# Reworked tail of the expert loop: load order around the last experts, a split last down-projection, and the final-norm sums

A Trainium2 kernel in Tile, reviewed for correctness before it was run.

## The reference

~~~python
import math
import jax, jax.numpy as jnp
from jax import lax
import numpy as np
D_MODEL = 1024
BATCH = 1
SEQ = 256
DEPTH = 1
CTX_LEN = 256
GRID_W = 64
F_GROUPS = 4
F_GROUP_DIM = 128
F_DIM = F_GROUPS * F_GROUP_DIM
NQK_HEADS = 4
NV_HEADS = 8
DK = 128
DV = 128
QK_DIM = NQK_HEADS * DK
V_DIM = NV_HEADS * DV
QKV_DIM = 2 * QK_DIM + V_DIM
CONV_K = 3
CHUNK = 64
BETA_OFF = QKV_DIM
A_OFF = BETA_OFF + 2 * NV_HEADS
GDN_IN_COLS = A_OFF + 2 * NV_HEADS
Z_OFF = GDN_IN_COLS
F_OFF = Z_OFF + V_DIM
GA_OFF = F_OFF + F_DIM
GB_OFF = GA_OFF + D_MODEL
IN_COLS = GB_OFF + D_MODEL
N_EXPERTS = 32
TOP_K = 4
D_EXPERT = D_MODEL
SWIGLU_ALPHA = 1.702
SWIGLU_LIMIT = 7.0
MOE_BLOCK = 128
EPS = 1e-6
kernel_name = 'hybrid_fnet_gdn_moe_dit_block'
def rmsnorm(x, g):
    xf = x.astype(jnp.float32)
    y = xf * lax.rsqrt(jnp.mean(xf * xf, axis=-1, keepdims=True) + EPS)
    return (y * g.astype(jnp.float32)).astype(x.dtype)
def modulate(h, shift, scale):
    return h * (1.0 + scale) + shift
def l2norm(t):
    t = t.astype(jnp.float32)
    return t * lax.rsqrt(jnp.sum(t * t, axis=-1, keepdims=True) + EPS)
def short_conv_grid(t, w, rows):
    B, L, C = t.shape
    y = lax.conv_general_dilated(t.reshape(B, rows, GRID_W, C), w[:, :, None, :], (1, 1), 'SAME',
                                 dimension_numbers=('NHWC', 'HWIO', 'NHWC'), feature_group_count=C)
    return y.reshape(B, L, C)
def short_conv_seq(t, w):
    C = t.shape[-1]
    return lax.conv_general_dilated(t, w[CONV_K // 2][:, None, :], (1,), 'SAME',
                                    dimension_numbers=('NWC', 'WIO', 'NWC'), feature_group_count=C)
def gdn_inputs(p, conv_w, rows):
    B, L, _ = p.shape
    qkv = p[..., :QKV_DIM]
    qkv = jax.nn.silu(short_conv_grid(qkv, conv_w, rows) if rows is not None else short_conv_seq(qkv, conv_w))
    rep = NV_HEADS // NQK_HEADS
    q = jnp.repeat(l2norm(qkv[..., :QK_DIM].reshape(B, L, NQK_HEADS, DK)) * DK ** -0.5, rep, axis=2)
    k = jnp.repeat(l2norm(qkv[..., QK_DIM:2 * QK_DIM].reshape(B, L, NQK_HEADS, DK)), rep, axis=2)
    v = qkv[..., 2 * QK_DIM:].reshape(B, L, NV_HEADS, DV)
    beta = jax.nn.sigmoid(p[..., BETA_OFF:A_OFF].astype(jnp.float32)).reshape(B, L, 2, NV_HEADS)
    a_raw = p[..., A_OFF:GDN_IN_COLS].astype(jnp.float32).reshape(B, L, 2, NV_HEADS)
    return q, k, v, a_raw, beta
def chunk_gated_delta(q, k, v, log_g, beta, s0):
    B, L, H, _ = q.shape
    n = L // CHUNK
    f32 = jnp.float32
    def blocks(t):
        t = t.astype(f32).reshape((B, n, CHUNK, H) + t.shape[3:])
        return jnp.moveaxis(t, 3, 1)
    qc, kc, vc, bc = blocks(q), blocks(k), blocks(v), blocks(beta)
    gc = jnp.cumsum(blocks(log_g), axis=-1)
    incl = jnp.tril(jnp.ones((CHUNK, CHUNK), bool))
    strict = jnp.tril(jnp.ones((CHUNK, CHUNK), bool), -1)
    decay = jnp.exp(jnp.where(incl, gc[..., :, None] - gc[..., None, :], -jnp.inf))
    kk = jnp.einsum('bhnid,bhnjd->bhnij', kc, kc)
    lower = jnp.where(strict, bc[..., :, None] * kk * decay, 0.0)
    rhs = jnp.concatenate([bc[..., None] * vc, (bc * jnp.exp(gc))[..., None] * kc], axis=-1)
    sol = lax.linalg.triangular_solve(jnp.eye(CHUNK, dtype=f32) + lower, rhs,
                                      left_side=True, lower=True, unit_diagonal=True)
    u_new, w = sol[..., :DV], sol[..., DV:]
    qk = jnp.einsum('bhnid,bhnjd->bhnij', qc, kc) * decay
    q_dec = qc * jnp.exp(gc)[..., None]
    g_end = gc[..., -1]
    k_dec = kc * jnp.exp(g_end[..., None] - gc)[..., None]
    def step(S, xs):
        u_c, w_c, qk_c, qd_c, kd_c, ge_c = xs
        u = u_c - jnp.einsum('bhck,bhkv->bhcv', w_c, S)
        o = jnp.einsum('bhck,bhkv->bhcv', qd_c, S) + jnp.einsum('bhij,bhjv->bhiv', qk_c, u)
        S = jnp.exp(ge_c)[..., None, None] * S + jnp.einsum('bhck,bhcv->bhkv', kd_c, u)
        return S, o
    xs = tuple(jnp.moveaxis(t, 2, 0) for t in (u_new, w, qk, q_dec, k_dec, g_end))
    s_fin, o = lax.scan(step, s0.astype(f32), xs)
    o = jnp.moveaxis(jnp.moveaxis(o, 0, 2), 1, 3).reshape(B, L, H, DV)
    return o, s_fin
def gdn_bidir(q, k, v, a_raw, beta, a_log, dt_bias, s0_f, s0_b):
    log_g = -jnp.exp(a_log.astype(jnp.float32)) * jax.nn.softplus(a_raw + dt_bias.astype(jnp.float32))
    o_f, s_f = chunk_gated_delta(q, k, v, log_g[:, :, 0], beta[:, :, 0], s0_f)
    flip = lambda t: jnp.flip(t, axis=1)
    o_b, s_b = chunk_gated_delta(flip(q), flip(k), flip(v), flip(log_g[:, :, 1]), flip(beta[:, :, 1]), s0_b)
    return o_f + flip(o_b), s_f, s_b
def fourier_mix(f):
    B, L, _ = f.shape
    fg = f.astype(jnp.float32).reshape(B, L, F_GROUPS, F_GROUP_DIM)
    return jnp.fft.fftn(fg, axes=(1, 3), norm='ortho').real.reshape(B, L, F_DIM).astype(f.dtype)
def merge_branches(p, o, gdn_norm_g, w_fourier_out, w_gdn_out, w_merge_out):
    B, L, _ = p.shape
    z = p[..., Z_OFF:F_OFF].astype(jnp.float32).reshape(B, L, NV_HEADS, DV)
    yb = o * lax.rsqrt(jnp.mean(o * o, axis=-1, keepdims=True) + EPS) * gdn_norm_g.astype(jnp.float32) * jax.nn.silu(z)
    yb = yb.reshape(B, L, V_DIM).astype(p.dtype) @ w_gdn_out
    ya = fourier_mix(p[..., F_OFF:GA_OFF]) @ w_fourier_out
    ga = jax.nn.sigmoid(p[..., GA_OFF:GB_OFF])
    gb = jax.nn.sigmoid(p[..., GB_OFF:IN_COLS])
    return (ga * ya + gb * yb) @ w_merge_out
def moe_ffn(h, w_router, b_router, w_gate, b_gate, w_up, b_up, w_down, b_down):
    N, D = h.shape
    logits = h.astype(jnp.float32) @ w_router.astype(jnp.float32) + b_router.astype(jnp.float32)
    top_val, top_idx = lax.top_k(logits, TOP_K)
    top_w = jax.nn.softmax(top_val, axis=-1)
    flat_e = top_idx.reshape(-1)
    flat_tok = jnp.repeat(jnp.arange(N, dtype=jnp.int32), TOP_K)
    order = jnp.argsort(flat_e)
    e_sorted = flat_e[order]
    counts = jnp.bincount(flat_e, length=N_EXPERTS)
    padded = (counts + MOE_BLOCK - 1) // MOE_BLOCK * MOE_BLOCK
    pad_end = jnp.cumsum(padded)
    pad_start = pad_end - padded
    grp_start = jnp.cumsum(counts) - counts
    dest = pad_start[e_sorted] + jnp.arange(N * TOP_K, dtype=jnp.int32) - grp_start[e_sorted]
    n_blocks = -(-(N * TOP_K + N_EXPERTS * (MOE_BLOCK - 1)) // MOE_BLOCK)
    n_slots = n_blocks * MOE_BLOCK
    slot_tok = jnp.full((n_slots,), N, jnp.int32).at[dest].set(flat_tok[order])
    slot_w = jnp.zeros((n_slots,), jnp.float32).at[dest].set(top_w.reshape(-1)[order])
    block_e = jnp.minimum(jnp.searchsorted(pad_end, jnp.arange(n_blocks, dtype=jnp.int32) * MOE_BLOCK, side='right'),
                          N_EXPERTS - 1)
    h_pad = jnp.concatenate([h, jnp.zeros((1, D), h.dtype)], axis=0)
    xb = h_pad[slot_tok].reshape(n_blocks, MOE_BLOCK, D)
    def expert_block(args):
        xe, e = args
        gate = jnp.minimum(xe @ w_gate[e] + b_gate[e], SWIGLU_LIMIT)
        up = jnp.clip(xe @ w_up[e] + b_up[e], -SWIGLU_LIMIT, SWIGLU_LIMIT)
        act = (up + 1.0) * gate * jax.nn.sigmoid(SWIGLU_ALPHA * gate)
        return act @ w_down[e] + b_down[e]
    yb = lax.map(expert_block, (xb, block_e)).reshape(n_slots, D)
    out = jnp.zeros((N + 1, D), jnp.float32).at[slot_tok].add(yb.astype(jnp.float32) * slot_w[:, None])
    return out[:N].astype(h.dtype)
def setup_inputs(seed: int = 0) -> dict:
    key = jax.random.key(seed)
    ks = jax.random.split(key, 32)
    D = D_MODEL
    nrm = lambda k, shape, s: jax.random.normal(k, shape, jnp.float32) * s
    dt = jnp.exp(jax.random.uniform(ks[11], (DEPTH, 2, NV_HEADS), jnp.float32, math.log(1e-3), math.log(1e-1)))
    return {
        'x': nrm(ks[0], (BATCH, SEQ, D), 1.0),
        'c': nrm(ks[1], (BATCH, D), 1.0),
        'ctx': nrm(ks[2], (BATCH, CTX_LEN, D), 1.0),
        'c_ctx': nrm(ks[3], (D,), 1.0),
        'w_mod': nrm(ks[4], (DEPTH, D, 6 * D), 0.5 * D ** -0.5),
        'b_mod': nrm(ks[5], (DEPTH, 6 * D), 0.02),
        'norm1_g': 1.0 + nrm(ks[6], (DEPTH, D), 0.05),
        'norm2_g': 1.0 + nrm(ks[7], (DEPTH, D), 0.05),
        'w_in': nrm(ks[8], (DEPTH, D, IN_COLS), D ** -0.5),
        'conv_w': nrm(ks[9], (DEPTH, CONV_K, CONV_K, QKV_DIM), 1.0 / CONV_K),
        'a_log': jnp.log(jax.random.uniform(ks[10], (DEPTH, 2, NV_HEADS), jnp.float32, 1.0, 16.0)),
        'dt_bias': dt + jnp.log(-jnp.expm1(-dt)),
        'gdn_norm_g': 1.0 + nrm(ks[12], (DEPTH, DV), 0.05),
        'w_fourier_out': nrm(ks[13], (DEPTH, F_DIM, D), F_DIM ** -0.5),
        'w_gdn_out': nrm(ks[14], (DEPTH, V_DIM, D), V_DIM ** -0.5),
        'w_merge_out': nrm(ks[15], (DEPTH, D, D), D ** -0.5),
        'w_router': nrm(ks[16], (DEPTH, D, N_EXPERTS), D ** -0.5),
        'b_router': nrm(ks[17], (DEPTH, N_EXPERTS), 0.01),
        'w_gate': nrm(ks[18], (DEPTH, N_EXPERTS, D, D_EXPERT), D ** -0.5),
        'b_gate': nrm(ks[19], (DEPTH, N_EXPERTS, D_EXPERT), 0.01),
        'w_up': nrm(ks[20], (DEPTH, N_EXPERTS, D, D_EXPERT), D ** -0.5),
        'b_up': nrm(ks[21], (DEPTH, N_EXPERTS, D_EXPERT), 0.01),
        'w_down': nrm(ks[22], (DEPTH, N_EXPERTS, D_EXPERT, D), D_EXPERT ** -0.5),
        'b_down': nrm(ks[23], (DEPTH, N_EXPERTS, D), 0.01),
        'final_norm_g': 1.0 + nrm(ks[24], (D,), 0.05),
    }
def reference(x, c, ctx, c_ctx, w_mod, b_mod, norm1_g, norm2_g, w_in, conv_w, a_log, dt_bias, gdn_norm_g,
              w_fourier_out, w_gdn_out, w_merge_out, w_router, b_router, w_gate, b_gate, w_up, b_up,
              w_down, b_down, final_norm_g):
    B, L, D = x.shape
    rows = L // GRID_W
    h_ctx = ctx
    for l in range(DEPTH):
        last = l == DEPTH - 1
        mod = (jax.nn.silu(c) @ w_mod[l] + b_mod[l])[:, None, :]
        sh1, sc1, g1, sh2, sc2, g2 = jnp.split(mod, 6, axis=-1)
        mod_c = jax.nn.silu(c_ctx) @ w_mod[l] + b_mod[l]
        csh1, csc1, cg1, csh2, csc2, cg2 = jnp.split(mod_c, 6)
        u_ctx = modulate(rmsnorm(h_ctx, norm1_g[l]), csh1, csc1)
        p_ctx = u_ctx @ (w_in[l][:, :GDN_IN_COLS] if last else w_in[l])
        q, k, v, a_raw, beta = gdn_inputs(p_ctx, conv_w[l], None)
        zero = jnp.zeros((B, NV_HEADS, DK, DV), jnp.float32)
        o_ctx, s_f, s_b = gdn_bidir(q, k, v, a_raw, beta, a_log[l], dt_bias[l], zero, zero)
        u = modulate(rmsnorm(x, norm1_g[l]), sh1, sc1)
        p = u @ w_in[l]
        q, k, v, a_raw, beta = gdn_inputs(p, conv_w[l], rows)
        o, _, _ = gdn_bidir(q, k, v, a_raw, beta, a_log[l], dt_bias[l], s_f, s_b)
        x = x + g1 * merge_branches(p, o, gdn_norm_g[l], w_fourier_out[l], w_gdn_out[l], w_merge_out[l])
        h2 = modulate(rmsnorm(x, norm2_g[l]), sh2, sc2)
        x = x + g2 * moe_ffn(h2.reshape(B * L, D), w_router[l], b_router[l], w_gate[l], b_gate[l],
                             w_up[l], b_up[l], w_down[l], b_down[l]).reshape(B, L, D)
        if not last:
            h_ctx = h_ctx + cg1 * merge_branches(p_ctx, o_ctx, gdn_norm_g[l], w_fourier_out[l], w_gdn_out[l], w_merge_out[l])
            hc2 = modulate(rmsnorm(h_ctx, norm2_g[l]), csh2, csc2)
            n_ctx = h_ctx.shape[1]
            h_ctx = h_ctx + cg2 * moe_ffn(hc2.reshape(B * n_ctx, D), w_router[l], b_router[l], w_gate[l], b_gate[l],
                                          w_up[l], b_up[l], w_down[l], b_down[l]).reshape(B, n_ctx, D)
    return rmsnorm(x, final_norm_g)
_drawn_inputs = setup_inputs
def setup_inputs(seed=0):
    import zlib
    import numpy as np
    out = dict(_drawn_inputs(seed))
    spreads = {}
    factors = {'ctx': 4.506,
     'c_ctx': 5.917,
     'norm1_g': 3.125,
     'gdn_norm_g': 6.589,
     'b_router': 40.194,
     'b_gate': 64.0,
     'b_up': 64.0,
     'b_down': 64.0,
     'norm2_g': 6.104}
    for name, (base, spread) in spreads.items():
        noise = np.random.default_rng([zlib.crc32(name.encode()), seed]).standard_normal(out[name].shape)
        drawn = base * np.exp(spread * noise) if base else spread * noise
        out[name] = __import__('jax').numpy.asarray(drawn.astype(out[name].dtype))
    for name, factor in factors.items():
        out[name] = (out[name] * factor).astype(out[name].dtype)
    return out
~~~

## The kernel before

This version passed the check below.

Parts that the change does not touch are left out, as marked.

~~~python
from contextlib import ExitStack
from itertools import chain
import numpy as np
import concourse.bass as bass
import concourse.tile as tile
from concourse import mybir
from concourse._compat import with_exitstack
F32 = mybir.dt.float32
F32R = mybir.dt.float32r
U32 = mybir.dt.uint32
I32 = mybir.dt.int32
AF = mybir.ActivationFunctionType
ALU = mybir.AluOpType
AX = mybir.AxisListType
PSUM = bass.MemoryType.PSUM
D = 1024
EPS = 1e-6
DK = 128
NE = 32
CAP = 64
NOV = 15
NPP = 5
NSG = 3
NPP2 = 3
FT = ((1, 1, 0, 0, 1, 0, 0, 0, 0, 0, 0, 1, 1, 0, 0, 0), 3)
MODB = (0, 2, 0, 1, 1, 3, 1, 0, 2, 2, 2, 2)
EP = 1
FP = 1
AG = ((2, 2), (2, 1))
ZV = (0, 0, 1, 0, 0, 0, 0, 0)
NKR = 2
BP = (1, 2)
EN1 = 'GG'
EN2 = 'VV'
NZ = 1
FS = (1, 1, 1, 1, 1, 1, 2, 3, 1, 3, 3, 3, 3, 2, 0, 2)
KOFF, QOFF, VOFF, BOFF, ZOFF, FOFF, GAOFF, GBOFF = 512, 0, 1024, 2048, 2080, 3104, 3616, 4640
_C = {}
# ... lines 39 to 44 left out
NCST = _o
NKEPT, NEARLY = _C["mle"][0], _C["cl"][0]
# ... lines 47 to 84 left out
def hybrid_block(es: ExitStack, tc: tile.TileContext, cst, x, c, ctx, c_ctx, w_mod, b_mod, norm1_g, norm2_g, w_in,
# ... lines 86 to 88 left out
    V, A, G, PE, SP = nc.vector, nc.scalar, nc.gpsimd, nc.tensor, nc.sync
    mm = PE.matmul
    cp = es.enter_context(tc.tile_pool(name="cp", bufs=1))
    pk = es.enter_context(tc.tile_pool(name="pk", bufs=2))
    pp = es.enter_context(tc.tile_pool(name="pp", bufs=NPP, side="right"))
    t1 = es.enter_context(ExitStack())
    tmp = t1.enter_context(tc.tile_pool(name="tmp", bufs=2))
    ring = es.enter_context(ExitStack())
    sg = ring.enter_context(tc.tile_pool(name="sg", bufs=NSG, side="right"))
    rg = ring.enter_context(tc.tile_pool(name="rg", bufs=3, side="right"))
    ps = t1.enter_context(tc.tile_pool(name="ps", bufs=1, space=PSUM))
    _nb = {"pj": 2, "pf": 2, "sc": 4}
    _tb = {"a": 3, "b": 2, "bv": 2, "rr": 2, "ye": 2, "ff": 3, "mr": 1}
    def P(tag):
        return ps.tile([128, 512], F32, name="ps_" + tag, tag=tag, bufs=_nb[tag])
    def T(tag):
        return tmp.tile([128, 512], F32, name=tag, tag=tag, bufs=_tb[tag])
    def sm(name, *shape):
        return cp.tile([128, *shape], F32, name=name)
    def smt(name, *shape):
        return tmp.tile([128, *shape], F32, name=name, bufs=1)
    def page(name, dtype=F32, tag="sg"):
        return (sg if tag == "sg" else pk).tile([128, 2048], dtype, name=name, tag=tag)
    def pages(name, dtype=F32):
        t_ = pp.tile([128, 4096], dtype, name=name, tag="pp")
        return [t_[:, 0:2048], t_[:, 2048:4096]]
    def load(src, name, tag="sg", t_=None):
        t_ = page(name, tag=tag) if t_ is None else t_
        n = src.shape[1]
# ... lines 118 to 124 left out
    def raw_tile(src):
        r = rg.tile([128, 1024], F32, name="raw", tag="raw", bufs=3)
        last_raw[0] = SP.dma_start(out=r.rearrange("p (k n) -> p k n", k=src.shape[1]), in_=src).ins
        return r
    def wsplit(src, eng, r=None):
        k = src.shape[1]
        r = r or raw_tile(src)
        hi = rg.tile([128, 1024], F32R, name="hi", tag="hi", bufs=3)
        lo = rg.tile([128, 1024], F32R, name="lo", tag="lo", bufs=3)
# ... lines 134 to 234 left out
    dram = es.enter_context(tc.tile_pool(name="dram", bufs=1, space=bass.MemoryType.DRAM))
    mdram = dram.tile([2, 4, 512], F32, name="mdram")
# ... lines 237 to 291 left out
    beta = smt("beta", 4, 16)
    A.activation(beta, ba[:, :, 0:16], AF.Exp, scale=-1.0)
    V.tensor_scalar_add(beta, beta, 1.0)
    V.reciprocal(beta, beta)
# ... lines 296 to 298 left out
    A.activation(e1, zz, AF.Abs)
    A.activation(e1, e1, AF.Exp, scale=-1.0)
    w1 = smt("w1", 4, 16)
    V.tensor_scalar_add(w1, e1, 1.0)
# ... lines 303 to 315 left out
    for d in range(2):
        r = lg[:, :, 8 * d:8 * d + 8]
        mm(p[:, 32 * d:32 * d + 32], C("mle" if d == 0 else "mge"), r, start=True, stop=True)
        mm(p[:, 64 + 32 * d:96 + 32 * d], C("mgt" if d == 0 else "mlt"), r, start=True, stop=True)
        mm(p[:, 128 + 64 * d:192 + 64 * d], C("par0" if d == 0 else "par1").broadcast_to([128, 128]), lg, start=True, stop=True)
    ex = smt("ex", 256)
    A.activation(ex, p[:, 0:256], AF.Exp)
# ... lines 323 to 334 left out
    def conv(raw, has_ctx, j, dst):
        w_ = 512 if has_ctx else 256
        o = 256 if has_ctx else 0
        acc = T("a")
        A.activation(acc[:, :w_], raw[:, :w_], AF.Copy, scale=cw(4, j))
        def tap(ov, iv, wap):
            V.scalar_tensor_tensor(out=ov, in0=iv, scalar=wap, in1=ov, op0=ALU.mult, op1=ALU.add)
# ... lines 342 to 346 left out
        for dr in (-1, 0, 1):
            for dc in (-1, 0, 1):
                if dr == 0 and dc == 0:
                    continue
                r0, r1 = max(0, -dr), min(4, 4 - dr)
# ... lines 352 to 382 left out
    for h in range(4):
        w = wsplit(wcols(KOFF + 128 * h, 128), V, kraw[h] if h < NKR else None)
        p = P("pj")
        for s in range(2):
# ... lines 387 to 399 left out
    for t2 in range(2):
        pv = pkk[t2].rearrange("p (m n) -> p m n", n=64)
        kd = T("bv").rearrange("p (m n) -> p m n", n=64)
        q = slice(8 * t2, 8 * t2 + 8)
        V.tensor_tensor(out=kd, in0=pv, in1=bc3(C("ceq"), 8, 64), op=ALU.mult)
        V.tensor_reduce(out=ssk[:, q], in_=kd, axis=AX.X, op=ALU.add)
        V.tensor_scalar_add(ssk[:, q], ssk[:, q], EPS)
        V.reciprocal(nk2[:, q], ssk[:, q])
        V.tensor_tensor(out=kd, in0=pv, in1=nk2[:, q].rearrange("p (m o) -> p m o", o=1).broadcast_to([128, 8, 64]), op=ALU.mult)
        for tl in range(2):
            for d in range(2):
                t = 2 * t2 + tl
                gv = ah[d][:, 8 * t:8 * t + 8, :].rearrange("p (g o) n -> p g o n", o=2)
                (G if (t, d) in AG else V).tensor_tensor(out=gv, in0=gv, in1=kd[:, 4 * tl:4 * tl + 4, :].rearrange("p g (o n) -> p g o n", o=1).broadcast_to([128, 4, 2, 64]),
                                        op=ALU.mult)
    def byh(v):
# ... lines 416 to 423 left out
    def fill_zf():
        for g in range(4):
            p = P("pf")
            for kq in range(2):
                w = wsplit(wcols(ZOFF + 256 * g, 256, 4, 4 * kq), G)
                for t in range(2):
                    mm3(p[:, 256 * t:256 * t + 256],
                        [(u(1, 4 * kq + k, 128 * t, 128 * t + 128), (w[0][:, k, :], w[1][:, k, :])) for k in range(4)], start=(kq == 0 and t == 0), stop=(kq == 1 and t == 1))
            for hh in range(2):
                r = slice(64 * hh, 64 * hh + 64)
# ... lines 434 to 439 left out
        for g2 in range(2):
            p = P("pf")
            for kq in range(2):
                w = wsplit(wcols(FOFF + 256 * g2, 256, 4, 4 * kq), G)
                for t in range(2):
                    mm3(p[:, 256 * t:256 * t + 256],
                        [(u(1, 4 * kq + k, 128 * t, 128 * t + 128), (w[0][:, k, :], w[1][:, k, :])) for k in range(4)], start=(kq == 0 and t == 0), stop=(kq == 1 and t == 1))
            fs = T("ff")
            A.copy(fs, p)
            yield
            for gl in range(2):
# ... lines 451 to 456 left out
                p = P("pf")
                mm(p[:, 0:256], C("cc"), y1[:, 0:256], start=True, stop=False)
                mm(p[:, 0:256], C("sc"), y1[:, 256:512], start=False, stop=True)
                A.copy(zT[:, 0, g, :], p[:, 0:256])
                V.tensor_tensor(out=zT[:, 1, g, :], in0=p[:, 0:256], in1=zT[:, 0, g, :].bitcast(F32), op=ALU.subtract)
# ... lines 462 to 501 left out
    def fill_q():
        for h in range(4):
            w = wsplit(wcols(QOFF + 128 * h, 128), G)
            p = P("pj")
            proj(p[:, 0:256], w, 1)
            conv(p, False, h, qT[:, h, :])
            yield
        p = P("sc")
# ... lines 510 to 529 left out
        for d in range(2):
            qm = T("a")
            V.tensor_tensor(out=qm.rearrange("p (m n) -> p m n", n=64), in0=p.rearrange("p (m n) -> p m n", n=64),
                            in1=bc3(C("cle" if d == 0 else "cge"), 8, 64), op=ALU.mult)
            for t in range(2):
                dd = T("ye")
# ... lines 536 to 565 left out
    for d in range(2):
        o = 32 * d
        V.scalar_tensor_tensor(out=xc[:, d], in0=ah[d][:, :, o:o + 32], scalar=par32[d], in1=ah[d][:, :, 32 - o:64 - o],
                               op0=ALU.mult, op1=ALU.add)
        V.transpose(xt[:, d].rearrange("p j i -> p (j i)") if d == 0 else xt[:, d].rearrange("p i j -> p j i"),
                    xc[:, d].rearrange("p m j -> p j m"))
    for s in range(31):
        n = 31 - s
        pv = prod[:, 0:2 * n * (s + 1)].rearrange("p (d i c) -> p d i c", d=2, i=n)
        V.tensor_tensor(out=pv, in0=tt[:, :, s, 0:s + 1].rearrange("p d (o c) -> p d o c", o=1).broadcast_to([128, 2, n, s + 1]),
                        in1=xt[:, :, s, s + 1:32].rearrange("p d (i o) -> p d i o", o=1).broadcast_to([128, 2, n, s + 1]), op=ALU.mult)
        tv = tt[:, :, s + 1:32, 0:s + 1]
        V.tensor_tensor(out=tv, in0=tv, in1=pv, op=ALU.subtract)
    take(fz, NZ)
    ub = [v.rearrange("p (d m n) -> p d m n", d=2, n=64) for v in pages("ub")]
# ... lines 581 to 592 left out
    for s in range(2):
        for d in range(2):
            for b in range(2):
                A.activation(ub[s][:, d, :, 32 * b:32 * b + 32], uc[:, d, 16 * s:16 * s + 16, :], AF.Copy, scale=par32[b])
    for s in range(2):
        p = P("sc")
        pv = p.rearrange("p (m n) -> p m n", n=32)
        for ml in range(16):
            m = 16 * s + ml
            for d in range(2):
                for hh in range(2):
                    k0 = 64 * hh + 32 * (1 - d)
                    o0 = 64 * hh + 32 * d
                    mm(pv[o0:o0 + 32, ml, :], ah[d][k0:k0 + 32, m, 32 * d:32 * d + 32], uc[k0:k0 + 32, d, m, :], start=True, stop=True)
        A.activation(yt[:, 16 * s:16 * s + 16, :], pv, AF.Copy, scale=-1.0)
        p = P("sc")
        pv = p.rearrange("p (m n) -> p m n", n=32)
        for ml in range(16):
            m = 16 * s + ml
            for q in range(4):
                r = slice(32 * q, 32 * q + 32)
                mm(pv[r, ml, :], tb[r, q % 2, m, :], yt[r, m, :], start=True, stop=True)
        for d in range(2):
            ov = ub[s][:, d, :, 32 * (1 - d):32 * (1 - d) + 32]
            V.scalar_tensor_tensor(out=ov, in0=pv, scalar=par32[d], in1=ov, op0=ALU.mult, op1=ALU.add)
    gab = [page("ga").rearrange("p (j t) -> p j t", j=8)]
    qk = qk.rearrange("p (d t h n) -> p d t h n", d=2, t=2, h=8)
    S = o_st = None
    Sp = [v.rearrange("p (d n) -> p d n", d=2) for v in pages("S")]
    fill = chain(fill_q(), fz, fill_gates())
    for s in range(2):
        if s == 1:
            o_st = vtok[0]
            gab.append(ub[0].rearrange("p d m n -> p (d m n)").rearrange("p (j t) -> p j t", j=8))
        for n in range(4):
            st = 4 * s + n
            ch = (n, 3 - n)
            ti = [2 * s + ch[d] // 2 for d in range(2)]
            hf = [ch[d] % 2 for d in range(2)]
            R = [slice(64 * hf[d], 64 * hf[d] + 64) for d in range(2)]
            sl = (0, 1, 1, 0)[n]
            first, last = st == 0, st == 7
            Sn = None if last else Sp[st % 2]
            for g in range(2):
                gs = slice(512 * g, 512 * g + 512)
                bv = T("bv")
                for d in range(2):
                    G.tensor_tensor(out=bv[R[d]].rearrange("p (h n) -> p h n", h=4), in0=vtok[s][R[d], ch[d] // 2, gs].rearrange("p (h n) -> p h n", h=4),
                                    in1=mix[R[d], 0, st, 4 * g:4 * g + 4].rearrange("p (h o) -> p h o", o=1).broadcast_to([64, 4, 128]), op=ALU.mult)
                if first:
                    rr = bv
                else:
                    p = P("sc")
                    for kl in range(2):
# ... lines 647 to 651 left out
                    for hl in range(4):
                        V.scalar_tensor_tensor(out=rr[:, hl * 128:hl * 128 + 128], in0=p[:, hl * 128:hl * 128 + 128],
                                               scalar=mix[:, 1, st, 4 * g + hl:4 * g + hl + 1], in1=bv[:, hl * 128:hl * 128 + 128],
                                               op0=ALU.mult, op1=ALU.add)
                p = P("sc")
                for hl in range(4):
                    h = 4 * g + hl
                    for d in range(2):
                        mm(p[R[d], hl * 128:hl * 128 + 128], ub[s][R[d], d, (ti[d] - 2 * s) * 8 + h, :], rr[R[d], hl * 128:hl * 128 + 128], start=True, stop=True)
                if not last:
                    ye = T("ye")
                    V.tensor_tensor(out=ye.rearrange("p (h n) -> p h n", h=4), in0=p.rearrange("p (h n) -> p h n", h=4),
                                    in1=mix[:, 2, st, 4 * g:4 * g + 4].rearrange("p (h o) -> p h o", o=1).broadcast_to([128, 4, 128]), op=ALU.mult)
                if s == 1:
                    ysb = T("a")
                    A.copy(ysb, p)
                if not last:
                    for d in range(2):
                        p = P("sc")
# ... lines 671 to 674 left out
                        if first:
                            A.copy(Sn[:, d, gs], p)
                        else:
                            for hl in range(4):
                                h = 4 * g + hl
                                V.scalar_tensor_tensor(out=Sn[:, d, h * 128:h * 128 + 128], in0=S[:, d, h * 128:h * 128 + 128],
                                                       scalar=ege[:, hf[d], ti[d], 8 * d + h:8 * d + h + 1], in1=p[:, hl * 128:hl * 128 + 128],
                                                       op0=ALU.mult, op1=ALU.add)
                if s == 1:
                    p = P("sc")
                    for hl in range(4):
                        h = 4 * g + hl
                        for d in range(2):
                            mm(p[R[d], hl * 128:hl * 128 + 128], qk[R[d], d, ch[d] // 2, h, :], ysb[R[d], hl * 128:hl * 128 + 128], start=True, stop=True)
                    isb = T("b")
                    if n < 2:
                        A.copy(isb, p)
                    else:
                        V.tensor_tensor(out=isb, in0=p, in1=o_st[:, sl, gs], op=ALU.add)
                    p = P("sc")
                    for kl in range(2):
                        kh = 2 * g + kl
                        for d in range(2):
                            o = (ti[d] - 2) * 128 + 64 * hf[d]
                            mm(p[R[d], 256 * kl:256 * kl + 256], qT[:, kh, o:o + 64], S[:, d, kh * 256:kh * 256 + 256], start=True, stop=True)
                    for hl in range(4):
                        h = 4 * g + hl
                        V.scalar_tensor_tensor(out=o_st[:, sl, h * 128:h * 128 + 128], in0=p[:, hl * 128:hl * 128 + 128],
                                               scalar=mix[:, 3, st, h:h + 1], in1=isb[:, hl * 128:hl * 128 + 128], op0=ALU.mult, op1=ALU.add)
                take(fill, FS[2 * st + g])
            S = Sn
    for _ in fill:
        pass
    ahead, nload, pp2 = [], [0], []
    order = [(w_gate, 0), (w_up, 0)]
    for e in range(NE):
        order += [(w_gate, e + 1), (w_up, e + 1)] if e + 1 < NE else []
        order.append((w_down, e))
    def page4(src):
        r = nload[0] - NPP
        nload[0] += 1
        pool, tag = (pp, "pp") if r < 0 or r % (NPP + NPP2) >= NPP2 else (pp2[0], "pp2")
        t_ = pool.tile([128, 4096], F32, name="we", tag=tag).rearrange("p (k n) -> p k n", k=4)
        SP.dma_start(out=t_, in_=src)
        return t_
    def fetch(n=1):
        for _ in range(n):
            m, i = divmod(nload[0], 2)
            w, e = order[m]
            ahead.append(page4(w[0, e, 512 * i:512 * i + 512, :].rearrange("(p r) n -> p r n", r=4)))
    def wload():
        if len(ahead) < 2:
            fetch(2 - len(ahead))
        r = ahead[:2]
        del ahead[:2]
        return r
    ms = smt("ms", 2, 8)
    ybT = [v.rearrange("p (k c n) -> p k c n", k=8, c=4) for v in pages("ybT", F32R)]
    for sl in (1, 0):
        for h in range(8):
            junk = T("a")
            A.activation(junk[:, 0:128], o_st[:, sl, h * 128:(h + 1) * 128], AF.Square, accum_out=ms[:, sl, h:h + 1])
        msv = ms[:, sl, :].rearrange("p (h o) -> p h o", o=2)
        V.scalar_tensor_tensor(out=msv, in0=msv, scalar=1.0 / DK, in1=epsn[:, sl, :].rearrange("p (h o) -> p h o", o=1).broadcast_to([128, 4, 2]),
                               op0=ALU.mult, op1=ALU.add)
        G.tensor_tensor(out=ms[:, sl, :], in0=ms[:, sl, :], in1=mh[:, 0:8], op=ALU.pow)
        for h in range(8):
            V.scalar_tensor_tensor(out=o_st[:, sl, h * 128:(h + 1) * 128], in0=o_st[:, sl, h * 128:(h + 1) * 128], scalar=ms[:, sl, h:h + 1],
                                   in1=zg[:, sl, h * 128:(h + 1) * 128], op0=ALU.mult, op1=ALU.mult)
        for hq in range(2):
            p = P("sc")
            for hl in range(4):
                h = 4 * hq + hl
                PE.transpose(p[:, hl * 128:(hl + 1) * 128], o_st[:, sl, h * 128:(h + 1) * 128], ident)
            pv = p.rearrange("p (h c n) -> p h c n", h=4, c=2)
            for hh in range(2):
                ck = ((0, 3), (2, 1))[sl][hh]
                hv, lv = [y[:, 4 * hq:4 * hq + 4, ck, :] for y in ybT]
                A.copy(hv, pv[:, :, hh, :])
                V.tensor_tensor(out=lv, in0=pv[:, :, hh, :], in1=hv.bitcast(F32), op=ALU.subtract)
    mT = [page("mTh", F32R).rearrange("p (k t) -> p k t", k=8), page("mTl", F32R).rearrange("p (k t) -> p k t", k=8)]
    for j in range(8):
# ... lines 757 to 769 left out
    g1b, sh2b, a2b = [[spread(b, 2 * q + j, T(tag), SP) for j in range(2)] for b, q, tag in ((0, 0, "ff"), (0, 1, "ye"), (1, 0, "bv"))]
    x_pg = load(x[0].rearrange("(t p) d -> p t d", p=128), "x_pg", "pk")
    h2 = page("h2", tag="pk").rearrange("p (t d) -> p t d", t=2)
    p = P("sc")
# ... lines 774 to 783 left out
    def logits(g):
# ... lines 785 to 790 left out
        for t in range(2):
            for kl in range(2):
                mm(p_l[:, t * 32:t * 32 + 32], hT[:, (2 * t + kl) * 128:(2 * t + kl + 1) * 128], wr[:, 2 * g + kl, :],
                   start=(g == 0 and t == 0 and kl == 0), stop=(g == 3 and t == 1 and kl == 1))
    for g in range(4):
        p = P("pj")
        for kq in range(2):
# ... lines 798 to 800 left out
            for t in range(2):
                mm3(p[:, 256 * t:256 * t + 256],
                    [([m[:, 4 * kq + k, 128 * t:128 * t + 128] for m in mT], (w[0][:, k, :], w[1][:, k, :])) for k in range(4)],
                    start=(kq == 0 and t == 0), stop=(kq == 1 and t == 1))
        if g:
            logits(g - 1)
        mg = T("a")
        pv, gv = p.rearrange("p (t n) -> p t n", t=2), mg.rearrange("p (t n) -> p t n", t=2)
        gsl = slice(256 * g, 256 * g + 256)
        V.tensor_tensor(out=gv, in0=pv, in1=bc3(g1b[g // 2][:, 256 * (g % 2):256 * (g % 2) + 256], 2, 256), op=ALU.mult)
        V.tensor_tensor(out=x_pg[:, :, gsl], in0=x_pg[:, :, gsl], in1=gv, op=ALU.add)
        for t in range(2):
            A.activation(gv[:, t, :], x_pg[:, t, gsl], AF.Square, scale=1.0 / 32.0, accum_out=ss2[:, t, g:g + 1])
        V.tensor_tensor(out=h2[:, :, gsl], in0=x_pg[:, :, gsl], in1=bc3(a2b[g // 2][:, 256 * (g % 2):256 * (g % 2) + 256], 2, 256), op=ALU.mult)
    logits(3)
    ring.close()
    pp2.append(es.enter_context(tc.tile_pool(name="pp2", bufs=NPP2, side="right", reuse_waits="tile")))
    hp = es.enter_context(tc.tile_pool(name="hp", bufs=1, side="right", reuse_waits="tile"))
    h2p = hp.tile([128, 2, 8, 128], F32, name="h2p")
# ... lines 820 to 826 left out
    ix = tmp.tile([128, 2, 8], U32, name="ix", bufs=1)
# ... lines 828 to 844 left out
    mm(p[:, 0:32], C("before"), msk[:, 0, :], start=True, stop=True)
    mm(p[:, 32:64], C("before"), msk[:, 1, :], start=True, stop=False)
    mm(p[:, 32:64], C("ones").broadcast_to([128, 128]), msk[:, 0, :], start=False, stop=True)
    posm = sm("posm", 2, 32)
    V.scalar_tensor_tensor(out=posm, in0=p[:, 0:64].rearrange("p (t n) -> p t n", t=2), scalar=1.0, in1=msk, op0=ALU.add, op1=ALU.mult)
# ... lines 850 to 858 left out
    tmp2 = es.enter_context(tc.tile_pool(name="tmp2", bufs=2, reuse_waits="tile"))
    def T(tag, bufs=2, n=512):
        return tmp2.tile([128, n], F32, name=tag, tag=tag, bufs=bufs)
    ps2 = es.enter_context(tc.tile_pool(name="ps2", bufs=1, space=PSUM, reuse_waits="tile"))
    _nb2 = {"gu": 3, "dn": 1, "tp": 2, "st": 2}
    def Q(tag):
        return ps2.tile([128, 512], F32, name="ps_" + tag, tag=tag, bufs=_nb2[tag])
    biasr = tmp2.tile([128, 1024], F32R, name="biasr", bufs=1)
    bdn = T("ov", 1, 1024)
    pick = cp.tile([128, 64], F32R, name="pick")
    half = sm("half", 2)
    def bias_parts():
        braw = T("xg", 2, 1024)
        for b, src in enumerate((b_gate, b_up)):
            for g in range(2):
                for part in range(2):
                    r = slice(64 * g + 32 * part, 64 * g + 32 * part + 32)
                    A.dma_start(out=braw[r, 512 * b:512 * b + 512], in_=src[0, :, 512 * g:512 * g + 512])
        A.dma_start(out=bdn[64:96, :], in_=b_down[0])
        G.tensor_copy(biasr, braw)
        for g in range(2):
            r = slice(64 * g + 32, 64 * g + 64)
            G.tensor_tensor(out=biasr[r], in0=braw[r], in1=biasr[r].bitcast(F32), op=ALU.subtract)
        iv = ident.rearrange("p (g l e) -> p g l e", g=2, l=2)
        V.tensor_tensor(out=pick.rearrange("p (g e) -> p g e", g=2), in0=iv[:, :, 0, :], in1=iv[:, :, 1, :], op=ALU.add)
        V.tensor_reduce(out=half, in_=pick.bitcast(F32).rearrange("p (g e) -> p g e", g=2), axis=AX.X, op=ALU.add)
    ov = {}
    ov_ei = cp.tile([128, NOV], I32, name="ov_ei")
    ov_h, ov_p, ov_w = sm("ov_h", NOV), sm("ov_p", NOV, 2), sm("ov_w", NOV, 2)
    def first_part():
        wpad = T("oh", 2)
        V.memset(wpad, 0.0)
        wpv = wpad.rearrange("p (t n) -> p t n", n=128)
# ... lines 892 to 898 left out
        for t in range(2):
            for g in range(2):
                p = Q("st")
                mm(p, wT0[64:96, t * 128:(t + 1) * 128], bdn[64:96, 512 * g:512 * g + 512], start=True, stop=True)
                gsl = slice(512 * g, 512 * g + 512)
                bd = T("ys", 2)
                V.tensor_tensor(out=bd, in0=p, in1=g2b[g], op=ALU.mult)
                V.tensor_tensor(out=x_pg[:, t, gsl], in0=x_pg[:, t, gsl], in1=bd, op=ALU.add)
            yield
        p = Q("tp")
        mm(p[0:32, 0:128], msk[:, 0, :], C("ones").broadcast_to([128, 128]), start=True, stop=False)
        mm(p[0:32, 0:128], msk[:, 1, :], C("ones").broadcast_to([128, 128]), start=False, stop=True)
        nvT = T("oh", 2)[0:32, 0:128]
        V.tensor_single_scalar(nvT, p[0:32, 0:128], CAP + 0.5, ALU.is_gt)
        for b in range(2, 256 // CAP):
# ... lines 914 to 920 left out
        nov_i = cp.tile([128, 1], I32, name="nov_i")
# ... lines 922 to 945 left out
            yield
            V.tensor_tensor(out=sb_, in0=sel, in1=bc3(wt[:, t, :], NOV, 32), op=ALU.mult)
            V.tensor_reduce(out=ov_w[:, :, t], in_=sb_, axis=AX.X, op=ALU.add)
    last_ow, last_xg = [None], [None]
    def prep(pos, wgt, ne):
        n = 64 * ne
        oh = T("oh", 2)
        ohv = oh[:, 0:2 * n].rearrange("p (t e n) -> p t e n", t=2, e=ne)
        V.tensor_tensor(out=ohv, in0=iota.rearrange("p (a b n) -> p a b n", a=1, b=1).broadcast_to([128, 2, ne, 64]),
                        in1=pos.rearrange("p t (e o) -> p t e o", o=1).broadcast_to([128, 2, ne, 64]), op=ALU.is_equal)
        ow = T("ow", 2)
        owv = ow[:, 0:4 * n].rearrange("p (t e b n) -> p t e b n", t=2, e=ne, b=2)
        for b in range(2):
            last_ow[0] = G.tensor_tensor(out=owv[:, :, :, b, :], in0=ohv,
                                         in1=wgt.rearrange("p t (e o) -> p t e o", o=1).broadcast_to([128, 2, ne, 64]), op=ALU.mult).ins
        xg = T("xg", 2, 512 * ne).rearrange("p (k n) -> p k n", k=8)
        for kq in range(2):
            p = Q("tp")
            for kl in range(4):
                k = 4 * kq + kl
                for t in range(2):
                    mm(p[:, kl * n:(kl + 1) * n], h2p[:, t, k, :], oh[:, n * t:n * t + n], start=(t == 0), stop=(t == 1))
            last_xg[0] = A.copy(xg[:, 4 * kq:4 * kq + 4, :], p[:, 0:4 * n].rearrange("p (k n) -> p k n", k=4)).ins
        def weights():
            wT = T("wT", 2, 256 * ne).rearrange("p (e n) -> p e n", e=ne)
            p = Q("tp")
            for e in range(ne):
                for t in range(2):
                    PE.transpose(p[:, (2 * e + t) * 128:(2 * e + t + 1) * 128], ow[:, 2 * n * t + 128 * e:2 * n * t + 128 * e + 128], ident)
            A.copy(wT, p[:, 0:256 * ne].rearrange("p (e n) -> p e n", e=ne))
            return wT
        return xg, weights
    def rowsel(v):
        t_ = tmp2.tile([128, 128], F32R, name="rowsel", bufs=2)
        G.tensor_copy(t_.rearrange("p (g n) -> p g n", g=2), v.broadcast_to([128, 2, 64]))
        return t_
    def gate_up(wgu, xg, oneh):
        pp = []
        for b in range(2):
            p = Q("gu")
            for k in range(8):
                w = wgu[b][k // 4][:, k % 4, :]
                for g in range(2):
                    mm(p[64 * g:64 * g + 64, :], xg[:, k, :], w[:, 512 * g:512 * g + 512], start=(k == 0), stop=False)
            pp.append(p)
        for b in range(2):
            mm(pp[b], oneh, biasr[:, 512 * b:512 * b + 512], start=False, stop=True)
        gt = T("gt", 1)
        V.tensor_scalar_min(gt, pp[0], 7.0)
        sg = T("sg", 1)
        A.activation(sg, gt, AF.Sigmoid, scale=1.702)
        up = T("up", 1)
        V.tensor_scalar(up, pp[1], 7.0, -7.0, op0=ALU.min, op1=ALU.max)
        V.scalar_tensor_tensor(out=up, in0=up, scalar=1.0, in1=gt, op0=ALU.add, op1=ALU.mult)
        G.tensor_tensor(out=up, in0=up, in1=sg, op=ALU.mult)
        return up
    def act_T(up):
        p = Q("tp")
        for q in range(4):
            PE.transpose(p[:, q * 128:(q + 1) * 128], up[:, q::4], ident)
        aT = T("aT", 2).rearrange("p (q n) -> p q n", q=4)
        A.copy(aT, p.rearrange("p (q n) -> p q n", q=4))
        return aT
    def down(wd, aT, wT):
        p = Q("dn")
        for f in range(8):
            w = wd[f // 4][:, f % 4, :]
            for g in range(2):
                mm(p[64 * g:64 * g + 64, :], aT[:, f % 4, 64 * (f // 4):64 * (f // 4) + 64], w[:, 512 * g:512 * g + 512],
                   start=(f == 0), stop=(f == 7))
        ys = T("ys", 2)
        V.tensor_tensor(out=ys, in0=p, in1=g2r, op=ALU.mult)
        for t in range(2):
            for g in range(2):
                p = Q("st")
                mm(p, wT[64 * g:64 * g + 64, t * 128:(t + 1) * 128], ys[64 * g:64 * g + 64, :], start=True, stop=True)
                gsl = slice(512 * g, 512 * g + 512)
                V.tensor_tensor(out=x_pg[:, t, gsl], in0=x_pg[:, t, gsl], in1=p, op=ALU.add)
    def further_blocks():
        with tc.For_i(0, ov["n"]) as i:
            e = nc.values_load(ov_ei[0:1, bass.ds(i, 1)], engines=[mybir.EngineType.SP], min_val=0, max_val=NE - 1)
            cur_ = T("cur", 1, 5)
            V.tensor_copy(cur_[:, 0:2], ov_p[:, bass.ds(i, 1), :].rearrange("p o t -> p (o t)"))
            V.tensor_copy(cur_[:, 2:4], ov_w[:, bass.ds(i, 1), :].rearrange("p o t -> p (o t)"))
            V.tensor_copy(cur_[:, 4:5], ov_h[:, bass.ds(i, 1)])
            def wfetch(w):
                ts = []
                for i in range(2):
                    t_ = pp.tile([128, 4096], F32, name="ovw", tag="pp").rearrange("p (k n) -> p k n", k=4)
                    SP.dma_start(out=t_, in_=w[0, bass.ds(e, 1), 512 * i:512 * i + 512, :].rearrange("o (p r) n -> p (o r) n", r=4))
                    ts.append(t_)
                return ts
            xg, weights = prep(cur_[:, 0:2].rearrange("p (t e) -> p t e", e=1), cur_[:, 2:4].rearrange("p (t e) -> p t e", e=1), 1)
            row = tmp2.tile([128, 2], F32, name="row", bufs=1)
            V.tensor_tensor(out=row, in0=cur_[:, 4:5].broadcast_to([128, 2]), in1=half, op=ALU.mult)
            oneh = rowsel(row.rearrange("p (g o) -> p g o", o=1))
            wgu = [wfetch(w_gate), wfetch(w_up)]
            aT = act_T(gate_up(wgu, xg, oneh))
            down(wfetch(w_down), aT, weights()[:, 0, :])
    def pair(j):
        return prep(posm[:, :, 2 * j:2 * j + 2], wt[:, :, 2 * j:2 * j + 2], 2)
    cur, pend = pair(0), None
    with tc.issue_after(last_xg[0]):
        bias_parts()
    with tc.issue_after(last_xg[0]):
        g2b = [spread(1, 2 + g, tmp2.tile([128, 512], F32, name="g2b", bufs=2), A) for g in range(2)]
    with tc.issue_after(last_ow[0]):
        g2r = tmp2.tile([128, 512], F32, name="g2r", bufs=1)
        for g in range(2):
            G.tensor_copy(g2r[64 * g:64 * g + 64], g2b[g][64 * g:64 * g + 64])
    fp = first_part()
    for e in range(NE):
        el = e % 2
        wgu = [wload(), wload()]
        oneh = rowsel(pick.bitcast(F32).rearrange("p (g e) -> p g e", g=2)[:, :, e:e + 1])
        up = gate_up(wgu, cur[0][:, :, 64 * el:64 * el + 64], oneh)
        if pend:
            down(wload(), *pend)
        if el == 0:
            wT = cur[1]()
        aT = act_T(up)
        if el == 1 and e + 1 < NE:
            cur = pair((e + 1) // 2)
        if e >= 2:
            take(fp)
        pend = (aT, wT[:, el, :])
    for _ in fp:
        pass
    w = wload()
    fng = T("ov", 1, 1024)
    A.dma_start(out=fng, in_=final_norm_g.rearrange("(o n) -> o n", o=1).broadcast_to([128, 1024]))
    down(w, *pend)
    further_blocks()
    ssf, rsf = sm("ssf", 2, 2), sm("rsf", 2)
    for t in range(2):
        for g in range(2):
            junk = T("ys", 2)
            A.activation(junk, x_pg[:, t, 512 * g:512 * g + 512], AF.Square, scale=1.0 / 32.0, accum_out=ssf[:, t, g:g + 1])
        V.tensor_scalar(rsf[:, t:t + 1], ssf[:, t, 0:1], ssf[:, t, 1:2], EPS, op0=ALU.add, op1=ALU.add)
        G.tensor_tensor(out=rsf[:, t:t + 1], in0=rsf[:, t:t + 1], in1=mh[:, 0:1], op=ALU.pow)
        for g in range(2):
            gsl = slice(512 * g, 512 * g + 512)
            V.scalar_tensor_tensor(out=x_pg[:, t, gsl], in0=x_pg[:, t, gsl], scalar=rsf[:, t:t + 1], in1=fng[:, gsl], op0=ALU.mult, op1=ALU.mult)
            (SP, A)[g].dma_start(out=out[0, t * 128:(t + 1) * 128, gsl], in_=x_pg[:, t, gsl])
_INS = ['x', 'c', 'ctx', 'c_ctx', 'w_mod', 'b_mod', 'norm1_g', 'norm2_g', 'w_in', 'conv_w', 'a_log', 'dt_bias', 'gdn_norm_g',
        'w_fourier_out', 'w_gdn_out', 'w_merge_out', 'w_router', 'b_router', 'w_gate', 'b_gate', 'w_up', 'b_up', 'w_down', 'b_down',
        'final_norm_g']
_OUTS = [((1, 256, 1024), 'float32')]
def kernel(**inputs):
    import numpy as _np
    import concourse.bacc as _bacc
    import concourse.tile as _tile
    from concourse import mybir as _mybir
    from concourse.bass_utils import run_bass_kernel_spmd as _run
    nc = _bacc.Bacc("TRN2", target_bir_lowering=False, num_devices=1)
    arrays, args = {}, []
    for name in ['cst'] + _INS:
        a = _np.ascontiguousarray(_constants() if name == 'cst' else inputs[name])
        arrays[f"in_{name}_dram"] = a
        args.append(nc.dram_tensor(f"in_{name}_dram", a.shape, _mybir.dt.from_np(a.dtype), kind="ExternalInput").ap())
    for i, (shape, dtype) in enumerate(_OUTS):
        dt = _mybir.dt.from_np(_np.dtype(dtype))
        args.append(nc.dram_tensor(f"out_{i}_dram", shape, dt, kind="ExternalOutput").ap())
    with _tile.TileContext(nc, schedule_with_timeline_sim=True) as tc:
        hybrid_block(tc, *args)
    r = _run(nc, [arrays], core_ids=[0])
    got = tuple(r.results[0][f"out_{i}_dram"] for i in range(len(_OUTS)))
    return got[0]
~~~

## The change

The change shortens the serial tail after the last expert's weights arrive. Expert 30's down-projection is loaded and run before expert 31's gate and up, so only one matrix remains to be fetched at the end. The last `gate_up` closes the gate half early and does its final product on VectorE. A new `down_last` works in two 256-column halves, so that scaling and scatter of one half overlap matmuls of the other, and the final sum of squares is shared between ScalarE and VectorE.

~~~diff
--- before.py
+++ after.py
@@ -707,10 +707,10 @@
         pass
     ahead, nload, pp2 = [], [0], []
     order = [(w_gate, 0), (w_up, 0)]
     for e in range(NE):
-        order += [(w_gate, e + 1), (w_up, e + 1)] if e + 1 < NE else []
-        order.append((w_down, e))
+        nxt = [(w_gate, e + 1), (w_up, e + 1)] if e + 1 < NE else []
+        order += [(w_down, e)] + nxt if e == NE - 2 else nxt + [(w_down, e)]
     def page4(src):
         r = nload[0] - NPP
         nload[0] += 1
         pool, tag = (pp, "pp") if r < 0 or r % (NPP + NPP2) >= NPP2 else (pp2[0], "pp2")
@@ -978,27 +978,27 @@
     def rowsel(v):
         t_ = tmp2.tile([128, 128], F32R, name="rowsel", bufs=2)
         G.tensor_copy(t_.rearrange("p (g n) -> p g n", g=2), v.broadcast_to([128, 2, 64]))
         return t_
-    def gate_up(wgu, xg, oneh):
+    def gate_up(wgu, xg, oneh, last=False):
         pp = []
         for b in range(2):
             p = Q("gu")
             for k in range(8):
                 w = wgu[b][k // 4][:, k % 4, :]
                 for g in range(2):
                     mm(p[64 * g:64 * g + 64, :], xg[:, k, :], w[:, 512 * g:512 * g + 512], start=(k == 0), stop=False)
             pp.append(p)
-        for b in range(2):
-            mm(pp[b], oneh, biasr[:, 512 * b:512 * b + 512], start=False, stop=True)
+            for c in ((b,) if last else (0, 1) if b else ()):
+                mm(pp[c], oneh, biasr[:, 512 * c:512 * c + 512], start=False, stop=True)
         gt = T("gt", 1)
         V.tensor_scalar_min(gt, pp[0], 7.0)
         sg = T("sg", 1)
         A.activation(sg, gt, AF.Sigmoid, scale=1.702)
         up = T("up", 1)
         V.tensor_scalar(up, pp[1], 7.0, -7.0, op0=ALU.min, op1=ALU.max)
         V.scalar_tensor_tensor(out=up, in0=up, scalar=1.0, in1=gt, op0=ALU.add, op1=ALU.mult)
-        G.tensor_tensor(out=up, in0=up, in1=sg, op=ALU.mult)
+        (V if last else G).tensor_tensor(out=up, in0=up, in1=sg, op=ALU.mult)
         return up
     def act_T(up):
         p = Q("tp")
         for q in range(4):
@@ -1020,8 +1020,33 @@
                 p = Q("st")
                 mm(p, wT[64 * g:64 * g + 64, t * 128:(t + 1) * 128], ys[64 * g:64 * g + 64, :], start=True, stop=True)
                 gsl = slice(512 * g, 512 * g + 512)
                 V.tensor_tensor(out=x_pg[:, t, gsl], in0=x_pg[:, t, gsl], in1=p, op=ALU.add)
+    def down_last(wd, aT, wT):
+        ph = [Q("gu"), Q("gu")]
+        pv = [p[:, 0:256] for p in ph]
+        def part(n, f):
+            for g in range(2):
+                mm(pv[n][64 * g:64 * g + 64, :], aT[:, f % 4, 64 * (f // 4):64 * (f // 4) + 64],
+                   wd[f // 4][:, f % 4, 512 * g + 256 * n:512 * g + 256 * n + 256], start=(f == 0), stop=(f == 7))
+        for f in range(4):
+            for n in range(2):
+                part(n, f)
+        ys = T("ys", 2)
+        ps_ = [[Q("st"), Q("st")], [Q("dn"), Q("gu")]]
+        def scatter(n):
+            for t in range(2):
+                for g in range(2):
+                    mm(ps_[n][t][:, 256 * g:256 * g + 256], wT[64 * g:64 * g + 64, t * 128:(t + 1) * 128],
+                       ys[64 * g:64 * g + 64, 256 * n:256 * n + 256], start=True, stop=True)
+                xv = x_pg[:, t, :].rearrange("p (g m) -> p g m", g=2)[:, :, 256 * n:256 * n + 256]
+                V.tensor_tensor(out=xv, in0=xv, in1=ps_[n][t].rearrange("p (g m) -> p g m", g=2), op=ALU.add)
+        for n in range(2):
+            for f in range(4, 8):
+                part(n, f)
+            V.tensor_tensor(out=ys[:, 256 * n:256 * n + 256], in0=pv[n], in1=g2r[:, 256 * n:256 * n + 256], op=ALU.mult)
+        for n in range(2):
+            scatter(n)
     def further_blocks():
         with tc.For_i(0, ov["n"]) as i:
             e = nc.values_load(ov_ei[0:1, bass.ds(i, 1)], engines=[mybir.EngineType.SP], min_val=0, max_val=NE - 1)
             cur_ = T("cur", 1, 5)
@@ -1055,12 +1080,14 @@
             G.tensor_copy(g2r[64 * g:64 * g + 64], g2b[g][64 * g:64 * g + 64])
     fp = first_part()
     for e in range(NE):
         el = e % 2
+        if e == NE - 1:
+            down(wload(), *pend)
         wgu = [wload(), wload()]
         oneh = rowsel(pick.bitcast(F32).rearrange("p (g e) -> p g e", g=2)[:, :, e:e + 1])
-        up = gate_up(wgu, cur[0][:, :, 64 * el:64 * el + 64], oneh)
-        if pend:
+        up = gate_up(wgu, cur[0][:, :, 64 * el:64 * el + 64], oneh, e == NE - 1)
+        if pend and e < NE - 1:
             down(wload(), *pend)
         if el == 0:
             wT = cur[1]()
         aT = act_T(up)
@@ -1073,15 +1100,15 @@
         pass
     w = wload()
     fng = T("ov", 1, 1024)
     A.dma_start(out=fng, in_=final_norm_g.rearrange("(o n) -> o n", o=1).broadcast_to([128, 1024]))
-    down(w, *pend)
+    down_last(w, *pend)
     further_blocks()
     ssf, rsf = sm("ssf", 2, 2), sm("rsf", 2)
     for t in range(2):
-        for g in range(2):
-            junk = T("ys", 2)
-            A.activation(junk, x_pg[:, t, 512 * g:512 * g + 512], AF.Square, scale=1.0 / 32.0, accum_out=ssf[:, t, g:g + 1])
+        A.activation(T("ys", 2), x_pg[:, t, 0:512], AF.Square, scale=1.0 / 32.0, accum_out=ssf[:, t, 0:1])
+        V.scalar_tensor_tensor(out=T("oh", 2), in0=x_pg[:, t, 512:1024], scalar=1.0 / D, in1=x_pg[:, t, 512:1024], op0=ALU.mult, op1=ALU.mult,
+                               accum_out=ssf[:, t, 1:2])
         V.tensor_scalar(rsf[:, t:t + 1], ssf[:, t, 0:1], ssf[:, t, 1:2], EPS, op0=ALU.add, op1=ALU.add)
         G.tensor_tensor(out=rsf[:, t:t + 1], in0=rsf[:, t:t + 1], in1=mh[:, 0:1], op=ALU.pow)
         for g in range(2):
             gsl = slice(512 * g, 512 * g + 512)
~~~

## The check

The check is the build for the chip, then a run in the instruction-level simulator with its race detector on. The run must end, and the outputs must be finite and agree with the reference within bounds. The ways it can end:

A. it passes
B. a data race: two accesses to the same memory (SBUF, PSUM or DRAM) that nothing orders, a PSUM bank conflict among them
C. a semaphore race: a wait that different increments can meet, or an increment or clear that is not ordered with a wait and can change what the wait sees
D. deadlock or hang: instructions wait on each other for ever, whether the build finds the cycle, the simulator stops, or the run times out
E. NaN or inf turns up in an output or on the way
F. wrong values: finite, but they differ from the reference by more than the check allows
G. a read of memory that was never written or still holds another tile's data, or an access out of bounds
H. the build refuses the kernel: no space, an operand or instruction that the hardware rules do not allow, or a check of the builder such as low-precision accumulation
I. the chip stops the program with an error

## The review, before the run

**Load order against use.** For e=29 `order` ends with gate30, up30, down29. For e=30 it adds down30, gate31, up31, and for e=31 it adds down31. The loop consumes gate30, up30, down29 at e=30. At e=31 it takes `down(wload(), *pend)`, then `wgu = [wload(), wload()]`, and after the loop `w = wload()`. The two sequences match, and the count stays at 96 matrices, or 192 pages. `page4` selects its pool by count alone, so pages are still released in the order they were loaded. No slot cycle arises.

**`pend` at e=31.** It holds expert 30's `aT` and `wT[:, 0, :]`. It is used once, because the later call is guarded by `e < NE - 1`. The final `pend` is expert 31's, with `wT[:, 1, :]`.

**`gate_up`.** The conditional parses as `(b,) if last else ((0, 1) if b else ())`. Non-last calls issue both bias matmuls after b=1, as before. The last call closes each bank after its own eight k steps. `pp[c]` is always already appended.

**PSUM slots.** The pool has gu 3 + dn 1 + tp 2 + st 2 = 8 banks, unchanged. `down_last` holds three gu tiles: `ph[0]`, `ph[1]` and `ps_[1][1]`. Expert 31's two gu tiles are read by VectorE before `up` exists, and `aT` depends on `up`, so all three slots can be freed. The dn slot was last used by expert 30's `down`. The two st slots are freed by earlier adds into `x_pg`.

**Accumulation in `ph`.** `part` leaves two groups open, but in different banks. Within a bank, g=0 and g=1 write partitions 0–63 and 64–127, which are different quadrants. Each `start=(f == 0)` therefore clears only its own bits.

**Columns.** `wd[...][512 * g + 256 * n ...]` lands at `pv[n][64g.., m]`. It is scaled by `g2r[:, 256n + m]`, whose row half g holds model columns 512g + c. The scatter writes columns `256 * g`, and `xv` addresses 512g + 256n + m. All three agree. The unwritten upper half of each `ph` bank is never read, and every column of each `ps_` tile is written before the add.

**Scatter, the place deserving least trust.** For one `ps_[n][t]`, two matmuls with K=64 come from rows 0–63 and 64–127. Both write all 128 partitions of the same bank, at columns 0–255 and 256–511. The old `down` gave each g its own st tile.

The Trainium skill's PSUM page says that writes from different row tiles into one bank and quadrant collide on silicon when they overlap. Both matmuls sit in the one PE stream, and the page also says matmuls start and complete in program order. A detector that orders accesses by engine and semaphore would see nothing unordered; one that models row tiles would report a bank conflict.

The second `start=True` clears only written bits, not the first half's data, and neither group accumulates further. The existing kernel relies on the same behaviour with many `start=True, stop=True` writes per bank. The add into `xv` reads both halves and so depends on both matmuls.

**Engines.** VectorE reads `pv[0]` while PE writes `pv[1]`, in another bank. Each VectorE op has at most one PSUM input. Moving the last product from GpSimd to VectorE changes only the engine.

**Final norm.** ScalarE computes Σ(x/32)² over columns 0–511. VectorE computes Σ x·(1/1024)·x over columns 512–1023. Both are x²/1024 sums into disjoint columns of `ssf`. `T("oh", 2)` is [128, 512], which matches its input, and that tag is otherwise idle there. The remaining assumption is that `accum_out` on `scalar_tensor_tensor` is accepted and sums; no visible line uses it that way.

**Space and numerics.** No new tags or larger tiles appear. The only rounding change is the order of the final sum and of the split operations.

Chances: A 0.68, B 0.14, C 0.01, D 0.04, E 0.01, F 0.04, G 0.02, H 0.05, I 0.01.

Forecast: A

## The result

The version failed with a data race.

~~~text
PsumBankConflict: PSUM bank conflict (core 0): PE WRITE(ps_st_8415) and the earlier PE WRITE(ps_st_8415) both use PSUM bank 6, partitions 0-31, and nothing orders them: the earlier instruction is PE instruction #4996 and engine PE is only synchronized with PE instructions through #4987. PSUM collision: two Tensor Engine matmuls from different row tiles (stationary operands at SBUF partitions 0 and 64, tiling mode 64x128) write the same PSUM bank quadrant (partitions 0-127 and 0-127) without ordering. The PE array runs different row tiles of one tiling mode concurrently; on trn2 this is NRT error 1004 (PSUM_COLLISION) at 4 or more fp32 columns per matmul and silently wrong sums at 1-2 columns. Order the two with a semaphore wait, or put them on different banks. (neuron-cc's scheduler fences such pairs, in a pass concourse does not run; Tile serializes the accesses to each PSUM bank.)
Prior Instruction I-8437 :  PE Matmult wait:S[DVE_49]>=954 out=[dt.float32@ps_st_8415_set:[[512, 128], [1, 256]]] in=[dt.float32@ys_8414_set:[[512, 64], [1, 256]], dt.float32@wT_8280_set+256:[[512, 64], [1, 128]]] start_tensor_calc=True stop_tensor_calc=True tile_size=(64, 128) tile_position=(0, 0) 
Current Instruction I-8438 :  PE Matmult out=[dt.float32@ps_st_8415_set+256:[[512, 128], [1, 256]]] in=[dt.float32@ys_8414_set+32768:[[512, 64], [1, 256]], dt.float32@wT_8280_set+33024:[[512, 64], [1, 128]]] start_tensor_calc=True stop_tensor_calc=True tile_size=(64, 128) tile_position=(64, 0)  update:S[PE_49]+=2
~~~

## The repair

A later version passed the same check. Against the failing version:

~~~diff
--- before.py
+++ after.py
@@ -1028,24 +1028,25 @@
             for g in range(2):
                 mm(pv[n][64 * g:64 * g + 64, :], aT[:, f % 4, 64 * (f // 4):64 * (f // 4) + 64],
                    wd[f // 4][:, f % 4, 512 * g + 256 * n:512 * g + 256 * n + 256], start=(f == 0), stop=(f == 7))
         for f in range(4):
             for n in range(2):
                 part(n, f)
         ys = T("ys", 2)
         ps_ = [[Q("st"), Q("st")], [Q("dn"), Q("gu")]]
         def scatter(n):
-            for t in range(2):
-                for g in range(2):
-                    mm(ps_[n][t][:, 256 * g:256 * g + 256], wT[64 * g:64 * g + 64, t * 128:(t + 1) * 128],
+            for g in range(2):
+                for t in range(2):
+                    mm(ps_[n][g][:, 256 * t:256 * t + 256], wT[64 * g:64 * g + 64, t * 128:(t + 1) * 128],
                        ys[64 * g:64 * g + 64, 256 * n:256 * n + 256], start=True, stop=True)
-                xv = x_pg[:, t, :].rearrange("p (g m) -> p g m", g=2)[:, :, 256 * n:256 * n + 256]
-                V.tensor_tensor(out=xv, in0=xv, in1=ps_[n][t].rearrange("p (g m) -> p g m", g=2), op=ALU.add)
+            for g in range(2):
+                xv = x_pg[:, :, 512 * g + 256 * n:512 * g + 256 * n + 256]
+                V.tensor_tensor(out=xv, in0=xv, in1=ps_[n][g].rearrange("p (t m) -> p t m", t=2), op=ALU.add)
         for n in range(2):
             for f in range(4, 8):
                 part(n, f)
             V.tensor_tensor(out=ys[:, 256 * n:256 * n + 256], in0=pv[n], in1=g2r[:, 256 * n:256 * n + 256], op=ALU.mult)
         for n in range(2):
             scatter(n)
     def further_blocks():
         with tc.For_i(0, ov["n"]) as i:
             e = nc.values_load(ov_ei[0:1, bass.ds(i, 1)], engines=[mybir.EngineType.SP], min_val=0, max_val=NE - 1)
~~~

## Why

The fault is in `scatter` inside `down_last`. For each `t` it runs `for g in range(2):` and issues `mm(ps_[n][t][:, 256 * g:256 * g + 256], wT[64 * g:64 * g + 64, t * 128:(t + 1) * 128],` with `ys[64 * g:64 * g + 64, ...]` as moving operand.

The contraction is only 64 rows. With `g=0` the operands start at SBUF partition 0, with `g=1` at partition 64, so the two matmuls occupy different row tiles of the array. Both write all 128 partitions of one tile, `ps_[n][t]`, which fills one bank. Only the columns differ, 0–255 and 256–511. Disjoint columns do not separate them, because the conflict is counted per bank and quadrant.

The message can be placed by its offsets. `wT` has 512 elements per partition and the last expert uses `wT[:, el, :]` with `el = 1`, which gives offset 256. The first instruction reads `wT_8280_set+256` and the start of `ys`, so it is n=0, t=0, g=0. The second reads `+33024`, which is 64 × 512 + 256, and `ys` at `+32768`, which is 64 × 512. That is n=0, t=0, g=1. The outputs are the same `ps_st_8415`, at 0 and at `+256`.

The first instruction carries `wait:S[DVE_49]>=954`. The second carries no wait. PE was synchronized with its own instructions only through #4987, and the earlier write is #4996. The array may run different row tiles concurrently, so issue order in the PE queue does not order these two writes. The detector stopped at this first pair. The same pattern holds for `ps_[0][1]`, `ps_[1][0]` and `ps_[1][1]`, but the message names only this pair.

The old `down` calls `p = Q("st")` inside its `g` loop, so each st tile there receives one row tile. Merging two `g` halves into one bank is what brought the collision in.

In the repair, the decisive edit is the index: `ps_[n][t][:, 256 * g:256 * g + 256]` becomes `ps_[n][g][:, 256 * t:256 * t + 256]`. Now `t` chooses the columns and `g` the bank. Both matmuls into one bank have stationary operands at the same partitions, and the two row tiles go to two banks. This cures the conflict; it does not hide it from the detector.

The new adds follow from that. Each bank now holds both `t` results for one `g`, so `xv` becomes `x_pg[:, :, 512 * g + 256 * n:512 * g + 256 * n + 256]`, the bank is viewed as `(t m)`, and the add must come after both `t` matmuls. Swapping the loop order alone, while keeping `ps_[n][t]`, would leave both row tiles in one bank and should not help (not run). With the new index and the old loop nest the banks would also stay separate (not run).

Two `start=True` matmuls still write each bank in the repaired version, and it passed, so the flags were not at fault. The new `order`, the early `down`, the changes in `gate_up`, the two open groups in `ph` and the split norm sums are untouched by the repair.

The evidence does not settle why Tile put no wait between the pair, although the message says that Tile serializes the accesses to each PSUM bank. An explicit wait between the two matmuls is the message's other remedy; it was not run.

## On a chip

Yes, harm is to be expected: the Trainium skill's PSUM page reports that two TensorE writes from different row tiles into one bank and quadrant raise error 1004 at four or more fp32 columns per matmul, and these matmuls write 256 each. The tool message says the same; no chip run of this kernel is shown.

## The review in hindsight

The review found the exact pair, called it the place deserving least trust, cited the rule and then chose A, leaving B at 0.14.

The step that went wrong is the use made of this sentence: "Both matmuls sit in the one PE stream, and the page also says matmuls start and complete in program order." The sentence repeats the page correctly, and the review left open which kind of detector would run; the fault was to let program order weigh against the collision. The same PSUM page reports error 1004 measured for two TensorE writes from different row tiles into one bank and quadrant, and both come from that one engine. The check counts bank conflicts as races, so the measured rule should have decided.

The sentence "The existing kernel relies on the same behaviour with many `start=True, stop=True` writes per bank" is about the written bits, where the review was right; it gives no support on row tiles. In the shown code, the old `down` takes a new st tile for each `g`. The substitution step `mm(pv[o0:o0 + 32, ml, :], ah[d][k0:k0 + 32, ...` ties each output quadrant to one row tile. Neither sends two row tiles into one quadrant of a bank. The review even noted that "The old `down` gave each g its own st tile", which was the contrast that mattered.

The findings on load order, slots and the norm sums hold; the repaired version keeps those lines and passed. The finding on columns is not contradicted, but the repair rewrites the column lines of `scatter`, so its pass does not test them as they stood.

## What to carry to other kernels

When matmuls with a contraction below 128 rows are packed into fewer PSUM banks, list for each bank and 32-partition quadrant the start partitions of the operands that feed it. Two different row tiles of one tiling mode writing one quadrant of a bank with no wait or explicit drain between them are a conflict even on disjoint columns, and sharing the PE queue does not order them. Let the row tile choose the bank and let the other loop index choose the columns, as the passing repair does. There each matmul is a whole group; where groups accumulate over several matmuls, check also that no `start=True` clears the written bits of another group still open in the same bank and quadrant.
